# A change to a kernel

A Trainium2 kernel in raw Bass. Each change is traced through the code before it is run; then its result is given, and at the end why.

## The inputs

From the reference program:

~~~python
D_MODEL = 1024
BATCH = 1
SEQ = 256
DEPTH = 2
N_EVEN = (DEPTH + 1) // 2
N_ODD = DEPTH // 2
EPS = 1e-6
GLA_HEADS = 4
GLA_DK = 64
GLA_DV = 128
GLA_RANK = 16
GLA_TAU = 16.0
GLA_CHUNK = 64
GLA_QK = GLA_HEADS * GLA_DK
GLA_V = GLA_HEADS * GLA_DV
SWA_HEADS = 8
SWA_KV_HEADS = 2
SWA_HEAD_DIM = 64
SWA_GROUP = SWA_HEADS // SWA_KV_HEADS
WINDOW = 128
SWA_BLOCK = 128
SWA_Q = SWA_HEADS * SWA_HEAD_DIM
SWA_KV = SWA_KV_HEADS * SWA_HEAD_DIM
N_BUCKETS = 32
MAX_DISTANCE = 128
IN_SPLITS = (GLA_QK, GLA_QK, GLA_V, GLA_V, GLA_RANK, SWA_Q, SWA_KV, SWA_KV)
IN_COLS = GLA_QK + GLA_QK + GLA_V + GLA_V + GLA_RANK + SWA_Q + SWA_KV + SWA_KV
MIX_OUT = GLA_V + SWA_Q
POOL_WINDOWS = (2, 4, 8, 16)
POOL_GROUP = D_MODEL // 4
D_FF = 4 * D_MODEL
DEPTH_2 = 1
PLE_DIM = 256
MOBA_HEADS = 8
MOBA_HEAD_DIM = D_MODEL // 16
MOBA_WIDTH = MOBA_HEADS * MOBA_HEAD_DIM
MOBA_BLOCK = 256
MOBA_TOPK = 3
MOBA_Q_CHUNK = 64
RET_HEADS = 4
RET_HEAD_DIM = D_MODEL // 8
RET_CHUNK = 256
def setup_inputs(seed=0):
    out = dict(first_inputs(seed))
    for name, value in second_inputs(seed + 1).items():
        if name != "x":
            out[name + "_2"] = value
    return out
def setup_inputs(seed=0):
    import zlib
    import numpy as np
    out = dict(_drawn_inputs(seed))
    spreads = {}
    factors = {'gla_b_gate': 6.075,
     'gla_norm_w': 5.666,
     'attn_sinks': 8.0,
     'attn_norm_2': 3.161,
     'ret_norm_2': 7.448,
     'ffn_norm_2': 11.904,
     'conv_b_2': 31.371,
     'ple_norm_2': 200.0,
     'final_norm_2': 23.822,
     'p_2': 8.0,
     'w_ple_2': 8.0,
     'w_ple_gate_2': 8.0}
    for name, (base, spread) in spreads.items():
        noise = np.random.default_rng([zlib.crc32(name.encode()), seed]).standard_normal(out[name].shape)
        drawn = base * np.exp(spread * noise) if base else spread * noise
        out[name] = __import__('jax').numpy.asarray(drawn.astype(out[name].dtype))
    for name, factor in factors.items():
        out[name] = (out[name] * factor).astype(out[name].dtype)
    return out
~~~

## The kernel

This version passes the check below. Parts that the changes do not touch are left out, as marked.

~~~python
from contextlib import ExitStack
import concourse.bass as bass
from concourse import mybir
P = 128
F32 = mybir.dt.float32
F32R = mybir.dt.float32r
I32 = mybir.dt.int32
ALU = mybir.AluOpType
ACT = mybir.ActivationFunctionType
AX_X = mybir.AxisListType.X
S = 256
D = 1024
DT = D // P
COLS = 256
KT = 8
RAW = 4
# ... lines 17 to 27 left out
POOL_PAD = 16
N_ATTN, N_OUT = 0, 9
# ... lines 30 to 39 stand in the diff
V_RET, V_PSCALE, V_CONVB, V_GLAW, V_BGATE, V_CONVW, V_C = 168, 172, 180, 202, 203, 205, 271
V_ALL = 279
SQUARES = (4, 8, 16, None, 24, 24, 28, 36, 40)
ATT_UNITS = 8
ROOTS = "natural_log_exp_and_others"
def spread(ap, n):
    return bass.AP(ap.tensor, ap.offset, [list(ap.ap[0]), [0, n], *[list(x) for x in ap.ap[1:]]])
# ... lines 47 to 53 left out
def build(nc, x, c, norm_w, ada_w, ada_b, attn_w_in, gla_w_gate, gla_b_gate, gla_norm_w, attn_sinks,
# ... lines 55 to 69 left out
    w_ple = k_major(w_ple_2[0])
# ... lines 71 to 75 left out
    with ctx:
        def sb(name, shape, dt=F32, scope=ctx):
            return scope.enter_context(nc.sbuf_tensor(name, shape, dt))
        def sem(name):
            return ctx.enter_context(nc.semaphore(name))
        raw = [sb(f"raw{s}", [P, KT, COLS]) for s in range(RAW)]
        w_hi = [sb(f"w_hi{s}", [P, KT, COLS], F32R) for s in range(2)]
        w_lo = [sb(f"w_lo{s}", [P, KT, COLS], F32R) for s in range(2)]
# ... lines 84 to 86 left out
        e_hi = sb("e_hi", [P, DT, S], F32R)
        e_lo = sb("e_lo", [P, DT, S], F32R)
        e_rest = sb("e_rest", [P, 2, D])
        X = sb("X", [P, DT, S])
        h_hi = sb("h_hi", [P, DT, S], F32R)
        h_lo = sb("h_lo", [P, DT, S], F32R)
        HN = [sb(f"HN{s}", [P, 2, S]) for s in range(2)]
        sq_sum = sb("sq_sum", [P, 2, S])
        sq = sb("sq", [P, 2, S])
        ln_ms = sb("ln_ms", [P, S])
        rstd = sb("rstd", [P, S])
        ones = sb("ones", [P, P])
        eps6 = sb("eps6", [P, 1])
        eps5 = sb("eps5", [P, 1])
        one = sb("one", [P, 1])
        C = sb("C", [P, C_DECAY + 4 * POOL_PAD])
        V = sb("V", [P, V_ALL])
        c_silu = sb("c_silu", [P, DT])
        c_tmp = sb("c_tmp", [P, DT])
        MOD = sb("MOD", [P, 4, 3 * DT])
        GAIN = sb("GAIN", [P, 4, DT])
        part_sums = sb("part_sums", [P, DT])
# ... lines 109 to 115 stand in the diff
            Q4 = sb("Q4", [P, 4, S], F32, att)
            K4 = sb("K4", [P, 4, S], F32, att)
# ... lines 118 to 125 left out
            GG = sb("GG", [P, 4, S], F32, att)
# ... lines 127 to 143 left out
        with ExitStack() as gated:
            f_hi = sb("f_hi", [P, F2T, S], F32R, gated)
            f_lo = sb("f_lo", [P, F2T, S], F32R, gated)
# ... lines 147 to 160 stand in the diff
                 for n in range(6)]
        sums_of = (ada_acc, ada_acc, ada_acc, late_acc)
        GQ, GK, GZ, GA, GB, EB, ENB, KE = (
# ... lines 164 to 171 left out
        ident, anti = C[:, C_ID:C_ID + P], C[:, C_ANTI:C_ANTI + P]
# ... lines 173 to 177 left out
        OSQ, RO = BIAS[:, 0:4, :], BIAS[:, 4:8, :]
# ... lines 179 to 182 left out
        G = [ctx.enter_context(nc.psum_tensor(f"G{n}", [P, 512], F32)) for n in range(4)]
        A = [ctx.enter_context(nc.psum_tensor(f"A{n}", [P, 512], F32)) for n in range(4)]
        def halves(bank):
            return bank[:, :].rearrange("p (t s) -> p t s", t=2)
        def sems(*names):
            return [sem(n) for n in names]
        consts_in, vecs_in, x_in, small_in, glr_in, table_out, table_in, decay_in, p_in, out_done = sems(
            "consts_in", "vecs_in", "x_in", "small_in", "glr_in", "table_out", "table_in", "decay_in",
            "p_in", "out_done")
        raw_full = sems(*(f"raw_full{n}" for n in range(RAW)))
        ada_full = sems(*(f"ada_full{n}" for n in range(3)))
        early_full = sems(*(f"early_full{n}" for n in range(6)))
        hi_done, lo_done, block_used, ada_used = sems("hi_done", "lo_done", "block_used", "ada_used")
        g_free = sems(*(f"g_free{n}" for n in range(4)))
        a_full = sems(*(f"a_full{n}" for n in range(4)))
        a_free = sems(*(f"a_free{n}" for n in range(4)))
        down_half, down_free0, down_free1 = sems("down_half", "down_free0", "down_free1")
        dve_step, act_step, pe_step = sems("dve_step", "act_step", "pe_step")
        norm_ready, hhi_ready, h_ready, ssq_ready, rstd_ready, ms5_scaled = sems(
            "norm_ready", "hhi_ready", "h_ready", "ssq_ready", "rstd_ready", "ms5_scaled")
        e5_hi, e5_ready = sems("e5_hi", "e5_ready")
        pool_done = sem("pool_done")
        acc_clear, mod_ready, setup_ready, c_sigmoid = sems("acc_clear", "mod_ready", "setup_ready", "c_sigmoid")
        g_split, g_ready, max_ready, prob_ready, prob_scaled, mix_ready = sems(
            "g_split", "g_ready", "max_ready", "prob_ready", "prob_scaled", "mix_ready")
        z_ready, decay_ready, exp_ready, gla_ready, osq_ready, ors_ready = sems(
            "z_ready", "decay_ready", "exp_ready", "gla_ready", "osq_ready", "ors_ready")
        uhi_ready, u_ready, pool_normed, pool_shifted, pool_squared = sems(
# ... lines 211 to 218 stand in the diff
            uses[bank] += 1
        def take_attention(r, v):
            if v < ATT_UNITS:
                take(f"scores{r}{v}", v % 2)
            if 1 <= v <= ATT_UNITS:
                take(f"turned{r}{v - 1}", 2)
# ... lines 225 to 246 left out
        take("ds2", 2)
        take_attention(0, 9)
        take_each(("go0", 0), ("go1", 1), ("gm0", 2), ("gm1", 3),
                  ("scale1a", 3), ("scale1b", 0), ("shift1a", 1), ("shift1b", 3), ("ms1", 2), ("gate1a", 0),
                  ("gate1b", 1), ("scale2", 3), ("ms2", 2), ("shift2", 3), ("gate2", 0), ("scale3a", 3),
                  ("scale3b", 2), ("shift3a", 0), ("shift3b", 1), ("ms3", 3), ("gate3a", 2), ("gate3b", 3),
# ... lines 253 to 261 stand in the diff
                pe.wait_ge(a_free[bank], before)
            return A[bank]
        def bank_done(name, ins):
            ins.then_inc(a_full[USE[name][0]], 1)
        def bank_full(eng, name):
            bank, before = USE[name]
            eng.wait_ge(a_full[bank], before + 1)
            return A[bank]
        def bank_read(name, ins):
            ins.then_inc(a_free[USE[name][0]], 1)
        def bank_was_read(eng, name):
            bank, before = USE[name]
            eng.wait_ge(a_free[bank], before + 1)
        PARTS = ("shift", "scale", "gate")
# ... lines 276 to 282 stand in the diff
            def load(n, src, i=0):
                if n >= RAW:
                    sp.wait_ge(lo_done, n - RAW + 1 + i * 4)
                sp.dma_start(raw[n % RAW][:, 0:k_tiles(n), :], src).then_inc(raw_full[n % RAW], 16)
            with nc.allow_non_contiguous_dma(reason="weight blocks"):
                sp.dma_start(C[:, 0:C_DECAY], shape_consts[:, 0:C_DECAY]).then_inc(consts_in, 16)
                sp.dma_start(C[:, C_DECAY:], shape_consts[:, C_CNT:C_ALL]).then_inc(consts_in, 16)
                rows = [(norm_w.rearrange("l s (t p) -> (l s t) p", p=P), 32, 0, 0),
# ... lines 291 to 300 left out
                for r, count, slot, at in rows:
                    sp.dma_start(vrows[at:at + count, slot, :], r).then_inc(vecs_in, 16)
                sp.dma_start(x_rows, x[0].rearrange("(k p) d -> p k d", p=P)).then_inc(x_in, 16)
# ... lines 304 to 311 left out
                sp.dma_start(hankel[:, :, :],
                             bass.AP(scratch, 0, [[1, P], [HANKEL, HEADS], [1, S]])).then_inc(table_in, 16)
                for j, col in enumerate(ATTN_COLS):
                    if 1 <= j < RAW:
                        sp.wait_ge(ada_used, (14, 16, 17)[j - 1])
# ... lines 317 to 329 left out
                for j in range(14):
                    load(N_IN2 + j, w_in2[:, :, j * COLS:(j + 1) * COLS])
                    if j == 4:
# ... lines 333 to 338 stand in the diff
                    for j in range(4):
                        w = w_up2 if j % 2 == 0 else w_gate2
                        load(N_FFN + j, w[:, :, bass.ds(i * 2 * COLS + (j // 2) * COLS, COLS)], i)
                for j in (20, 21):
# ... lines 343 to 361 stand in the diff
        def _(pool):
            def load(m, slot, k, part):
                pool.dma_start(ada_raw[slot][:, :], ada[m][:, k, part * D:(part + 1) * D]).then_inc(
                    ada_full[slot], 16)
            for t in range(3 * DT):
# ... lines 367 to 369 left out
                if 3 <= t < 9:
                    pool.dma_start(early[t - 3], ada[0][:, k, part * D:(part + 1) * D]).then_inc(
# ... lines 372 to 400 left out
        def _(pe):
# ... lines 402 to 406 left out
            def block_ready(n, i=0):
                pe.wait_ge(lo_done, n + 1 + i * 4)
            def g_empty(u, i=0):
                if u >= 4:
                    pe.wait_ge(g_free[u % 4], u // 4 + i)
            def feature_tile(n, dst, cols, kts, hi, lo, start=True, stop=True, split=None):
                for a, (kb, ka) in enumerate(kts):
                    if split and a % 2 == 0:
                        pe.wait_ge(h_ready, 4 * SPLIT[split] + a // 2 + 1)
                    last = product(dst, w_hi[n % 2][:, kb, cols], w_lo[n % 2][:, kb, cols],
                                   hi[:, ka, :], lo[:, ka, :], start and a == 0, stop and a == len(kts) - 1)
                return last
            def feature_block(n, u, split=None, i=0, order=range(KT)):
                block_ready(n, i)
                g_empty(u, i)
                for m in range(2):
                    last = feature_tile(n, halves(G[u % 4])[:, m, :], slice(m * P, m * P + P),
                                        [(k, k) for k in order], h_hi, h_lo, split=split if m == 0 else None)
                last.then_inc(block_used, 1)
# ... lines 426 to 446 left out
            def token_tile(n, dst, k, cols):
                for t in range(KT):
                    toks = slice(k * P, k * P + P)
                    pe.matmul(dst, h_hi[:, t, toks], w_hi[n % 2][:, t, cols], start=t == 0, stop=False)
                    pe.matmul(dst, h_hi[:, t, toks], w_lo[n % 2][:, t, cols], start=False, stop=False)
                    last = pe.matmul(dst, h_lo[:, t, toks], w_hi[n % 2][:, t, cols], start=False,
                                     stop=t == KT - 1)
                return last
# ... lines 455 to 460 left out
            def mean_square(norm, squares=sq_sum):
                pe.wait_ge(ssq_ready, SQUARES[norm])
                dst = bank_empty(pe, f"ms{norm}")
                for m in range(2):
                    last = pe.matmul(dst[:, 0:S], ones[:, :], squares[:, m, :], start=m == 0, stop=m == 1)
                bank_done(f"ms{norm}", last)
# ... lines 467 to 707 left out
            for j in (1, 2):
# ... lines 709 to 713 left out
                last.then_inc(block_used, 1)
# ... lines 715 to 720 left out
            for j in range(3, 14):
                if j in (4, 5, 10, 11):
                    token_block(N_IN2 + j, U_IN2 + j)
                else:
                    feature_block(N_IN2 + j, U_IN2 + j, split="n5" if j == 3 else None)
                for v, blocks in ((0, (0, 2)), (2, (4,)), (4, (1, 3)), (6, (5,))):
                    if j - 3 == v:
                        for u in (U_IN2 + n for n in blocks):
                            pe.wait_ge(g_free[u % 4], u // 4 + 1)
# ... lines 730 to 735 stand in the diff
            retention_scores((2, 3))
            for h in range(4):
                m, e = h // 2, h % 2
                bank_was_read(pe, f"rs{h}")
                if e == 0:
                    dst = bank_empty(pe, f"ro{m}")
                pe.matmul(dst[:, e * S:e * S + S], V4r[:, 0, h * P:h * P + P], RS[h][:, 0:S],
                          start=True, stop=False, skip_group_check=True)
                last = pe.matmul(dst[:, e * S + P:e * S + S], V4r[:, 1, h * P:h * P + P], RS[h][:, S:S + P],
# ... lines 745 to 759 stand in the diff
                n, u = N_FFN + j, U_FFN + j
                block_ready(n, i)
                g_empty(u, i)
                for m in range(2):
# ... lines 764 to 769 stand in the diff
                for j in range(2, 6):
                    gated_block(j, i)
            for g in range(4):
                for j in range(3):
                    n = N_FDOWN + 3 * g + j
                    block_ready(n)
                    pe.wait_ge(f_ready, (4, 8, 11)[j])
                    for m in range(2):
                        if j == 0:
                            pe.wait_ge((down_free0, down_free1)[m], 11 + g)
                        last = feature_tile(n, A[m][:, 0:S], slice(m * P, m * P + P),
                                            [(k, KT * j + k) for k in range(FDOWN_KT[j])], f_hi, f_lo,
                                            start=j == 0, stop=j == 2)
# ... lines 783 to 829 stand in the diff
            ada_at = [0]
            def split_lo(n, i=0):
                k = k_tiles(n)
                dve.wait_ge(hi_done, n + 1 + i * 4)
                dve.tensor_tensor(w_lo[n % 2][:, 0:k, :], raw[n % RAW][:, 0:k, :],
                                  w_hi[n % 2][:, 0:k, :].bitcast(F32), ALU.subtract).then_inc(lo_done, 1)
# ... lines 836 to 898 left out
            def add_squares(t, first):
                into = sq_sum if first else sq
                ins = dve.tensor_tensor(into[:, :, :], X[:, t:t + 2, :], X[:, t:t + 2, :], ALU.mult)
                if not first:
                    chain(ins)
                    ins = dve.tensor_tensor(sq_sum[:, :, :], sq_sum[:, :, :], sq[:, :, :], ALU.add)
                ins.then_inc(ssq_ready, 1)
                ssq[0] += 1
                dve.wait_ge(ssq_ready, ssq[0])
# ... lines 908 to 954 left out
            def low_pair(split, p, src, position=None, shift=None):
                position = p if position is None else position
                dve.wait_ge(hhi_ready, 4 * SPLIT[split] + position + 1)
                hi = h_hi[:, 2 * p:2 * p + 2, :].bitcast(F32)
                if shift is None:
                    ins = dve.tensor_tensor(h_lo[:, 2 * p:2 * p + 2, :], src, hi, ALU.subtract)
                else:
                    for m in range(2):
                        ins = dve.scalar_tensor_tensor(out=h_lo[:, 2 * p + m, :], in0=src[:, m, :],
                                                       scalar=shift[:, 2 * p + m:2 * p + m + 1],
                                                       in1=hi[:, m, :], op0=ALU.add, op1=ALU.subtract)
                ins.then_inc(h_ready, 1)
# ... lines 967 to 1260 left out
            def divided(j, dst, scale):
                u = U_IN2 + j
                dve.wait_ge(block_used, N_IN2 + j + 1)
                dve.scalar_tensor_tensor(out=dst, in0=halves(G[u % 4]), scalar=scale, in1=spread(r45, 2),
                                         op0=ALU.mult, op1=ALU.mult).then_inc(g_free[u % 4], 1)
# ... lines 1266 to 1276 left out
            split_lo(N_IN2 + 4)
            for j in range(3, 13):
                attention(1, j - 3, N_IN2 + j + 2)
                if j < 11:
                    norm_in_place(j - 3, V[:, V_FINAL:V_FINAL + DT])
# ... lines 1282 to 1294 stand in the diff
                chain(dve.tensor_tensor(RG[:, 2 * m:2 * m + 2, :], RG[:, 2 * m:2 * m + 2, :],
                                        RT[:, 2 * m:2 * m + 2, :], ALU.mult))
            for m in range(2):
                src = bank_full(dve, f"rm{m}")
                o = GG[:, 2 * m:2 * m + 2, :]
                bank_read(f"rm{m}", dve.scalar_tensor_tensor(out=o, in0=halves(src), scalar=-1.0 / P, in1=o,
# ... lines 1301 to 1306 stand in the diff
                for e in range(2):
                    h = 2 * m + e
                    ins = dve.scalar_tensor_tensor(out=MIX[:, 4 + h, :], in0=GG[:, h, :],
                                                   scalar=V[:, V_RET + h:V_RET + h + 1], in1=RO[:, h, :],
                                                   op0=ALU.mult, op1=ALU.mult)
                chain(ins)
                dve.tensor_tensor(mix, mix, RG[:, 2 * m:2 * m + 2, :], ALU.mult).then_inc(mix_ready, 1)
# ... lines 1314 to 1319 stand in the diff
            for j in range(4):
                residual_pair(N_OUT2 + j, U_OUT2 + j, 2 * j, None)
                if j < 3:
                    split_lo(N_OUT2 + j + 2)
                dve.wait_ge(e6_hi, j + 1)
                for t in (2 * j, 2 * j + 1):
                    ins = low_scaled(t, e_hi, e_lo, V[:, V_FFN2:V_FFN2 + DT])
                ins.then_inc(e6_ready, 1)
            split_lo(N_OUT2 + 5)
            dve.wait_ge(rstd_ready, 7)
            clear_sums()
            dve.memset(UP[:, :, 0:2], 0.0)
            def gated_up(j, i=0):
                u = U_FFN + j
                dve.wait_ge(block_used, N_FFN + j + 1 + i * 4)
                dve.tensor_tensor(UP[:, :, 2:], halves(G[u % 4]), spread(rstd[:, :], 2), ALU.mult
                                  ).then_inc(g_free[u % 4], 1)
                dve.wait_ge(g_free[u % 4], u // 4 + 1 + i)
# ... lines 1338 to 1351 left out
            def gated_gate(j, i=0):
# ... lines 1353 to 1355 left out
                dve.tensor_tensor(GU[:, :, :], halves(G[u % 4]), GU[:, :, :], ALU.mult
                                  ).then_inc(g_free[u % 4], 1)
# ... lines 1358 to 1371 left out
            for g in range(4):
                for j in range(3):
                    if j < 2:
                        split_lo(N_FDOWN + 3 * g + j + 2)
# ... lines 1376 to 1415 stand in the diff
            def split_hi(n, i=0):
                k = k_tiles(n)
                act.wait_ge(raw_full[n % RAW], 16 * (n // RAW + 1) + i * 16)
                if n >= 2:
                    act.wait_ge(block_used, n - 1 + i * 4)
                act.activation(w_hi[n % 2][:, 0:k, :], raw[n % RAW][:, 0:k, :], ACT.Copy
                               ).then_inc(hi_done, 1)
            def root(norm):
                src = bank_full(act, f"ms{norm}")
                bank_read(f"ms{norm}", act.activation(ln_ms[:, :], src[:, 0:S], ACT.Ln, bias=eps6[:, 0:1],
                                                      scale=1.0 / D))
                bank_was_read(act, f"ms{norm}")
                act.activation(rstd[:, :], ln_ms[:, :], ACT.Exp, scale=-0.5).then_inc(rstd_ready, 1)
            def high_norm(split, shift=None, before_last=None):
                for p in range(4):
                    if p == 3 and before_last is not None:
                        split_hi(before_last)
                    act.wait_ge(norm_ready, 4 * NORMED[split] + p + 1)
# ... lines 1434 to 1436 left out
                    else:
                        for m in range(2):
                            t = 2 * p + m
                            ins = act.activation(h_hi[:, t, :], src[:, m, :], ACT.Identity,
                                                 bias=shift[:, t:t + 1])
# ... lines 1442 to 1445 left out
            def leave(n, u, dst, scale=1.0):
                act.wait_ge(block_used, n + 1)
                act.activation(dst, halves(G[u % 4]), ACT.Copy, scale=scale).then_inc(g_free[u % 4], 1)
# ... lines 1449 to 1452 left out
            def attention(r, v):
# ... lines 1454 to 1460 left out
                if v < ATT_UNITS:
                    hp, keys = v // 2, S if v % 2 else P
                    act.wait_ge(max_ready, ATT_UNITS * r + v + 1)
                    for e in range(2):
# ... lines 1465 to 1468 left out
                        ins = act.activation(PR[:, v % 2, e, 0:keys], SS[:, v % 2, e, 0:keys], ACT.Exp,
                                             bias=nm, accum_out=stat[:, v % 2, 4 + e:5 + e])
# ... lines 1471 to 1565 left out
            def mlp(layer):
# ... lines 1567 to 1581 left out
                with act.Fori(0, 4) as i:
                    for j in range(4):
                        if layer and j == 3:
                            for m in range(2):
                                act.wait_ge((down_free0, down_free1)[m], i + 7)
                                at = bass.ds(i * 2 + m, 1)
                                act.activation(e_hi[:, at, :].rearrange("p a s -> p (a s)"),
                                               X[:, at, :].rearrange("p a s -> p (a s)"), ACT.Identity,
                                               scale=gain5[:, at]).then_inc(e5_hi, 1)
# ... lines 1591 to 1594 left out
            for g in range(4):
                act.wait_ge(pool_normed, g + 1)
                for t in (2 * g, 2 * g + 1):
                    ins = act.activation(pad[0][:, t, POOL_PAD:], pad[0][:, t, POOL_PAD:], ACT.Identity,
                                         bias=MOD[:, 2, t:t + 1])
# ... lines 1600 to 1604 left out
            for g in range(4):
                u = U_POOL + g
                act.wait_ge(g_free[u % 4], u // 4 + 1)
# ... lines 1608 to 1617 left out
            act.activation(rstd5[:, :], ln_ms5[:, :], ACT.Exp, scale=-0.5).then_inc(rstd_ready, 1)
            split_hi(N_IN2 + 2)
            high_norm("n5", before_last=N_IN2 + 3)
            split_hi(N_IN2 + 4)
            outs = [(Q4[:, 0:2, :], 0.125), (Q4[:, 2:4, :], 0.125), (K4[:, 0:2, :], 1.0),
                    (K4[:, 2:4, :], 1.0), (V4[:, :, 0:S], 1.0), (V4[:, :, S:2 * S], 1.0),
                    (RQ[:, 0:2, :], 1.0), (RQ[:, 2:4, :], 1.0), (RK[:, 0:2, :], 128 ** -0.5),
                    (RK[:, 2:4, :], 128 ** -0.5), (V4r[:, :, 0:S], 1.0), (V4r[:, :, S:2 * S], 1.0)]
# ... lines 1626 to 1648 stand in the diff
                if j < 3:
                    split_hi(N_OUT2 + j + 2)
                u = U_OUT2 + j
                act.wait_ge(g_free[u % 4], u // 4 + 1)
                for t in (2 * j, 2 * j + 1):
                    ins = high_scaled(t, e_hi, V[:, V_FFN2:V_FFN2 + DT])
                ins.then_inc(e6_hi, 1)
# ... lines 1656 to 1658 left out
            def gated_gate(j, i=0):
# ... lines 1660 to 1662 left out
                act.wait_ge(g_free[u % 4], u // 4 + 1 + i)
                at = bass.ds(i * 4 + 2 * p, 2)
                act.activation(f_hi[:, at, :], GU[:, :, :], ACT.Copy).then_inc(fhi_ready, 1)
            for j in range(2):
                split_hi(N_FFN + j + 2)
            gated_gate(1)
            with act.Fori(0, 5) as i:
                for j in range(2, 6):
                    split_hi(N_FFN + j + 2, i)
# ... lines 1672 to 1714 stand in the diff
        'conv_w_2', 'conv_b_2', 'w_down_2', 'ple_norm_2', 'w_ple_2', 'w_ple_gate_2', 'final_norm_2']
_OUTS = [((1, 256, 1024), 'float32')]
# ... lines 1717 to 1757 left out
~~~

## The check

Each version is built for the chip and then run in the instruction-level simulator with its race detector on. The run must end, and the outputs must be finite and agree with the reference within bounds. A version can fail by a data race, a semaphore race, a deadlock, NaN or inf, wrong values, a read of memory that it has not written, or a refusal by the build. The simulator fills memory that was never written with NaN and refuses most reads of bytes that still belong to an earlier tile. The race detector takes semaphore waits and drains, with what follows from them, as order. Queue order serves between TensorE's matmuls and transposes, except in the row-tile case below; on another engine it does not order a compute instruction's write after an earlier compute instruction's read, whatever the distance. It also counts as data races, when nothing orders them, two engines on one PSUM bank and 32-partition quadrant, reads included; two matmuls from different row tiles of one tiling mode into one bank and quadrant; and two Pool instructions in which different Q7 cores both read or both write the same 16 partitions, the cores being counted from each operand's start partition. A wait on an engine's compute instruction covers its earlier compute instructions. Most reads of SBUF or PSUM bytes last written under another tensor's name are refused, padding included.

## Change 1, to the kernel above

~~~diff
--- before.py
+++ after.py
@@ -30,10 +30,10 @@
 N_UP = (13, 46)
 N_DOWN = (29, 62)
 N_POOL = 45
-N_IN2, N_OUT2, N_FFN, N_FDOWN, N_PLE, N_PLEG = 78, 92, 96, 118, 130, 131
+N_IN2, N_PLE, N_OUT2, N_FFN, N_FDOWN, N_PLEG = 78, 92, 93, 97, 119, 131
 N_ALL = 135
 FDOWN_KT = (8, 8, 6)
-U_POOL, U_UP, U_IN2, U_OUT2, U_FFN, U_PLE, U_PLEG = 29, (13, 33), 49, 63, 67, 89, 93
+U_POOL, U_UP, U_IN2, U_PLE, U_OUT2, U_FFN, U_PLEG = 29, (13, 33), 49, 63, 67, 71, 93
 C_ID, C_ANTI, C_HOT, C_MASK, C_DIST, C_DECAY, C_CNT = 0, 128, 256, 384, 512, 768, 1792
 C_ALL = C_CNT + 4 * POOL_PAD
 V_NORM, V_ADAB, V_FINAL, V_ATTN2, V_FFN2, V_PLE2, V_FINAL2 = 0, 32, 128, 136, 144, 152, 160
@@ -109,7 +109,8 @@
         gate_ps = sb("gate_ps", [P, DT])
         final_sq = sb("final_sq", [P, DT])
         gain5 = sb("gain5", [P, DT])
-        t_ln, t_rstd = sb("t_ln", [P, 2]), sb("t_rstd", [P, 2])
+        t_ln, t_rstd, t_ms, t_rstd7 = (sb(n, [P, 2]) for n in ("t_ln", "t_rstd", "t_ms", "t_rstd7"))
+        tok_sq = sb("tok_sq", [P, 2, 4])
         with ExitStack() as att:
             MIX = sb("MIX", [P, DT, S], F32, att)
             BIAS = sb("BIAS", [P, HEADS, S], F32, att)
@@ -147,14 +148,12 @@
             UP = sb("UP", [P, 2, 2 + S], F32, gated)
             CV = sb("CV", [P, 2, S], F32, gated)
             GU = sb("GU", [P, 2, S], F32, gated)
-            PE8 = sb("PE8", [P, DT, S], F32, gated)
-            SG = sb("SG", [P, 2, S], F32, gated)
-            p_hi = sb("p_hi", [P, 2, S], F32R, gated)
-            p_lo = sb("p_lo", [P, 2, S], F32R, gated)
-            p_rows = sb("p_rows", [P, 2, S], F32, gated)
-            p_t = SG
+            x_tok = sb("x_tok", [P, 2, D], F32, gated)
             orow = sb("orow", [P, 2, D], F32, gated)
+            FIN2 = sb("FIN2", [P, D], F32, gated)
         relu = HN
+        p_rows, p_hi, p_lo, ple = HN[0], e_hi[:, 0:2, :], e_lo[:, 0:2, :], e_rest
+        SG = HN
         pool_squares = (sq_sum, sq, *HN)
         ln_ms5, rstd5 = sq[:, 0, :], sq[:, 1, :]
         early = [raw[1 + n // 2][:, 4 * (n % 2):4 * (n % 2) + 4, :].rearrange("p k n -> p (k n)")
@@ -211,8 +210,9 @@
             "uhi_ready", "u_ready", "pool_normed", "pool_shifted", "pool_squared")
         conv_ready, gelu_ready, fhi_ready, f_ready = sems("conv_ready", "gelu_ready", "fhi_ready", "f_ready")
         e6_hi, e6_ready, x_ready, sg_ready = sems("e6_hi", "e6_ready", "x_ready", "sg_ready")
-        phi_ready, p_ready, fin_ready, token_ms, token_rstd, rows_dve, rows_act = sems(
-            "phi_ready", "p_ready", "fin_ready", "token_ms", "token_rstd", "rows_dve", "rows_act")
+        phi_ready, ple_done, token_ms, token_rstd, rows_dve, rows_act = sems(
+            "phi_ready", "ple_done", "token_ms", "token_rstd", "rows_dve", "rows_act")
+        fin2_in, gate_half, row_ready, row_squared = sems("fin2_in", "gate_half", "row_ready", "row_squared")
         USE, uses = {}, [0] * 4
         def take(name, bank):
             USE[name] = (bank, uses[bank])
@@ -253,9 +253,10 @@
                   ("ms4", 2), ("ms5", 3))
         for v in range(ATT_UNITS + 2):
             take_attention(1, v)
+        take("pt", 2)
         take_each(*((f"rs{h}", h % 2) for h in range(4)))
         take_each(("ro0", 2), ("ro1", 3), ("rm0", 0), ("rm1", 1), ("rv0", 2), ("rv1", 3), ("ms6", 2),
-                  ("ms7", 2), ("pt", 3), ("out0", 0), ("out1", 1), ("out2", 2), ("out3", 3))
+                  ("rows0", 2), ("rows1", 3), ("rows2", 2), ("ms7", 3), ("rows3", 2))
         def bank_empty(pe, name):
             bank, before = USE[name]
             if before:
@@ -276,7 +277,7 @@
         SPLIT = {"n0": 0, "mix0": 1, "n1": 2, "pool": 3, "n3": 4, "n5": 5, "mix1": 6, "n7": 7}
         NORMED = {"n0": 0, "n1": 1, "pool": 2, "n3": 3, "n5": 4}
         def k_tiles(n):
-            return FDOWN_KT[(n - N_FDOWN) % 3] if N_FDOWN <= n < N_PLE else KT
+            return FDOWN_KT[(n - N_FDOWN) % 3] if N_FDOWN <= n < N_PLEG else KT
         block = ctx.enter_context(nc.Block())
         @block.sync
         def _(sp):
@@ -333,6 +334,13 @@
                         sp.wait_ge(h_ready, 4 * SPLIT["n5"] + 1)
                         sp.dma_start(DECAY, shape_consts[:, C_DECAY:C_CNT].rearrange(
                             "p (h s) -> p h s", h=4)).then_inc(decay_in, 16)
+                    if j == 5:
+                        sp.wait_ge(h_ready, 4 * SPLIT["n5"] + 4)
+                        sp.dma_start(p_rows[:, :, :], p_2[0, 0].rearrange("(k p) d -> p k d", p=P)
+                                     ).then_inc(p_in, 16)
+                sp.wait_ge(lo_done, N_PLE - RAW + 1)
+                sp.dma_start(raw[N_PLE % RAW][:, :, :].rearrange("p (k g) n -> p k (g n)", k=2), w_ple
+                             ).then_inc(raw_full[N_PLE % RAW], 16)
                 for j in range(4):
                     load(N_OUT2 + j, w_out2[:, :, j * COLS:(j + 1) * COLS])
                 with sp.Fori(0, 5) as i:
@@ -343,19 +351,16 @@
                     w = w_up2 if j % 2 == 0 else w_gate2
                     load(N_FFN + j, w[:, :, 10 * COLS:11 * COLS])
                 sp.wait_ge(e6_ready, 4)
-                sp.dma_start(p_rows[:, :, :], p_2[0, 0].rearrange("(k p) d -> p k d", p=P)).then_inc(p_in, 16)
+                sp.dma_start(FIN2[:, :], bass.AP(final_norm_2.tensor, final_norm_2.offset, [[0, P], [1, D]])
+                             ).then_inc(fin2_in, 16)
                 for g in range(4):
                     for j in range(3):
                         load(N_FDOWN + 3 * g + j,
                              w_down2[:, j * KT:j * KT + FDOWN_KT[j], g * COLS:(g + 1) * COLS])
-                sp.wait_ge(lo_done, N_PLE - RAW + 1)
-                sp.dma_start(raw[N_PLE % RAW][:, :, :].rearrange("p (k g) n -> p k (g n)", k=2), w_ple
-                             ).then_inc(raw_full[N_PLE % RAW], 16)
                 for j in range(4):
                     load(N_PLEG + j, w_pleg[:, :, j * COLS:(j + 1) * COLS])
-                for k in range(2):
-                    sp.wait_ge(rows_dve, k + 1)
-                    sp.wait_ge(rows_act, k + 1)
+                for k, done in ((1, rows_dve), (0, rows_act)):
+                    sp.wait_ge(done, 1)
                     sp.dma_start(out[0, k * P:(k + 1) * P, :], orow[:, k, :]).then_inc(out_done, 16)
                 sp.wait_ge(out_done, 32)
         @block.gpsimd
@@ -730,6 +735,13 @@
                 if j < 13:
                     attention(1, j - 3)
                 if j == 12:
+                    pe.wait_ge(p_in, 16)
+                    dst = bank_empty(pe, "pt")
+                    for t in range(2):
+                        for k in range(2):
+                            last = pe.transpose(dst[:, t * S + k * P:t * S + k * P + P],
+                                                p_rows[:, k, t * P:t * P + P], ident)
+                    bank_done("pt", last)
                     for u in range(U_IN2 + 8, U_IN2 + 12):
                         pe.wait_ge(g_free[u % 4], u // 4 + 1)
                     retention_scores((0, 1))
@@ -745,15 +757,33 @@
                                  start=False, stop=True, skip_group_check=True)
                 if e == 1:
                     bank_done(f"ro{m}", last)
-            for name, src in (("rm", GG), ("rv", OSQ)):
-                for m in range(2):
-                    if name == "rm":
-                        bank_was_read(pe, f"ro{m}")
-                    else:
-                        pe.wait_ge(osq_ready, 2 + m + 1)
-                    dst = bank_empty(pe, f"{name}{m}")
-                    bank_done(f"{name}{m}", pe.matmul(halves(dst), ones[:, :], src[:, 2 * m:2 * m + 2, :],
-                                                      start=True, stop=True))
+            def ple_group(g):
+                if g == 0:
+                    bank_was_read(pe, "pt")
+                    block_ready(N_PLE)
+                g_empty(U_PLE + g)
+                for k in range(2):
+                    o = halves(G[(U_PLE + g) % 4])[:, k, :]
+                    toks = slice(k * P, k * P + P)
+                    for t in range(2):
+                        wh, wl = w_hi[N_PLE % 2][:, 4 * t + g, :], w_lo[N_PLE % 2][:, 4 * t + g, :]
+                        pe.matmul(o, p_hi[:, t, toks], wh, start=t == 0, stop=False)
+                        pe.matmul(o, p_hi[:, t, toks], wl, start=False, stop=False)
+                        last = pe.matmul(o, p_lo[:, t, toks], wh, start=False, stop=t == 1)
+                last.then_inc(ple_done if g < 3 else block_used, 1)
+            for m in range(2):
+                bank_was_read(pe, f"ro{m}")
+                dst = bank_empty(pe, f"rm{m}")
+                bank_done(f"rm{m}", pe.matmul(halves(dst), ones[:, :], GG[:, 2 * m:2 * m + 2, :],
+                                              start=True, stop=True))
+            ple_group(0)
+            for m in range(2):
+                pe.wait_ge(osq_ready, 2 + m + 1)
+                dst = bank_empty(pe, f"rv{m}")
+                bank_done(f"rv{m}", pe.matmul(halves(dst), ones[:, :], OSQ[:, 2 * m:2 * m + 2, :],
+                                              start=True, stop=True))
+            for g in range(1, 4):
+                ple_group(g)
             for j in range(4):
                 feature_block(N_OUT2 + j, U_OUT2 + j, split="mix1" if j == 0 else None)
             def gated_block(j, i=0):
@@ -764,6 +794,14 @@
                     last = feature_tile(n, halves(G[u % 4])[:, m, :], slice(m * P, m * P + P),
                                         [(k, k) for k in range(KT)], e_hi, e_lo)
                 last.then_inc(block_used, 1)
+            def turn_rows(q):
+                pe.wait_ge(x_ready, 2 * q + 2)
+                dst = bank_empty(pe, f"rows{q}")
+                for k in range(2):
+                    for t in range(2):
+                        at = (2 * k + t) * P
+                        last = pe.transpose(dst[:, at:at + P], X[:, 2 * q + t, k * P:k * P + P], ident)
+                bank_done(f"rows{q}", last)
             early_block(N_FFN, U_FFN, e6_ready, (1, 2, 3, 4), ((6,),))
             gated_block(1)
             with pe.Fori(0, 5) as i:
@@ -783,47 +821,43 @@
                         if m == 0 and j == 2:
                             last.then_inc(down_half, 1)
                     last.then_inc(block_used, 1)
-                if g == 0:
-                    pe.wait_ge(p_in, 16)
-                    dst = bank_empty(pe, "pt")
-                    for t in range(2):
-                        for k in range(2):
-                            last = pe.transpose(dst[:, t * S + k * P:t * S + k * P + P],
-                                                p_rows[:, k, t * P:t * P + P], ident)
-                    bank_done("pt", last)
-            pe.wait_ge(p_ready, 1)
-            block_ready(N_PLE)
-            for g in range(4):
-                g_empty(U_PLE + g)
-                for m in range(2):
-                    last = feature_tile(N_PLE, halves(G[(U_PLE + g) % 4])[:, m, :], slice(m * P, m * P + P),
-                                        [(g, 0), (4 + g, 1)], p_hi, p_lo)
-                if g == 1:
-                    mean_square(7)
-            last.then_inc(block_used, 1)
-            def turn_out(q):
-                pe.wait_ge(fin_ready, q + 1)
-                dst = bank_empty(pe, f"out{q}")
+                    if j == 0 and g:
+                        turn_rows(g - 1)
+            def gate_block(j):
+                n = N_PLEG + j
+                block_ready(n)
                 for k in range(2):
-                    for t in range(2):
-                        at = (2 * k + t) * P
-                        last = pe.transpose(dst[:, at:at + P], X[:, 2 * q + t, k * P:k * P + P], ident)
-                bank_done(f"out{q}", last)
-            for j in range(4):
-                feature_block(N_PLEG + j, U_PLEG + j, split="n7" if j == 0 else None)
-                if j == 2:
-                    turn_out(0)
-            turn_out(1)
-            turn_out(2)
-            u = U_PLEG + 4
-            pe.wait_ge(ssq_ready, SQUARES[8])
-            g_empty(u)
+                    u = U_PLEG + 2 * j + k
+                    g_empty(u)
+                    last = token_tile(n, G[u % 4][:, 0:COLS], k, slice(0, COLS))
+                    last.then_inc(block_used if k else gate_half, 1)
+            n = N_PLEG
+            block_ready(n)
             for k in range(2):
-                for m in range(2):
-                    last = pe.matmul(G[u % 4][:, k:k + 1], sq_sum[:, m, k * P:k * P + P], ones[:, 0:1],
-                                     start=m == 0, stop=m == 1)
-            last.then_inc(token_ms, 1)
-            turn_out(3)
+                g_empty(U_PLEG + k)
+            for ks in (range(6), range(6, 8)):
+                for k in range(2):
+                    toks = slice(k * P, k * P + P)
+                    for t in ks:
+                        if k == 0 and t % 2 == 0:
+                            pe.wait_ge(h_ready, 4 * SPLIT["n7"] + t // 2 + 1)
+                        o, wh, wl = G[(U_PLEG + k) % 4][:, 0:COLS], w_hi[n % 2][:, t, :], w_lo[n % 2][:, t, :]
+                        pe.matmul(o, h_hi[:, t, toks], wh, start=t == 0, stop=False)
+                        pe.matmul(o, h_hi[:, t, toks], wl, start=False, stop=False)
+                        last = pe.matmul(o, h_lo[:, t, toks], wh, start=False, stop=t == 7)
+                    if ks[-1] == 7:
+                        last.then_inc(block_used if k else gate_half, 1)
+                if ks[0] == 0:
+                    pe.wait_ge(ssq_ready, SQUARES[7])
+                    sums = bank_empty(pe, "ms7")
+                    for k in range(2):
+                        for m in range(2):
+                            last = pe.matmul(sums[:, k:k + 1], sq_sum[:, m, k * P:k * P + P], ones[:, 0:1],
+                                             start=m == 0, stop=m == 1)
+                    bank_done("ms7", last)
+            turn_rows(3)
+            for j in range(1, 4):
+                gate_block(j)
         @block.vector
         def _(dve):
             chain = Chain(dve, dve_step)
@@ -1282,13 +1316,14 @@
             dve.wait_ge(decay_in, 16)
             for h in range(4):
                 if h == 2:
-                    split_lo(N_IN2 + 15)
+                    dve.wait_ge(phi_ready, 1)
+                    src = bank_full(dve, "pt")
+                    ins = dve.tensor_tensor(p_lo, halves(src), p_hi.bitcast(F32), ALU.subtract)
+                    bank_read("pt", ins)
                 src = bank_full(dve, f"rs{h}")
                 dve.tensor_tensor(RS[h][:, 0:S], src[:, 0:S], DECAY[:, h, :], ALU.mult)
                 bank_read(f"rs{h}", dve.tensor_tensor(RS[h][:, S:S + P], src[:, S:S + P], DECAY[:, h, 0:P],
                                                       ALU.mult))
-            for p in range(2):
-                low_pair("mix1", p, MIX[:, 2 * p:2 * p + 2, :])
             for m in range(2):
                 u = U_IN2 + 12 + m
                 dve.wait_ge(g_free[u % 4], u // 4 + 1)
@@ -1301,6 +1336,9 @@
                                                              op0=ALU.mult, op1=ALU.add))
                 bank_was_read(dve, f"rm{m}")
                 dve.tensor_tensor(OSQ[:, 2 * m:2 * m + 2, :], o, o, ALU.mult).then_inc(osq_ready, 1)
+            for p in range(2):
+                low_pair("mix1", p, MIX[:, 2 * p:2 * p + 2, :])
+            split_lo(N_OUT2)
             for m in range(2):
                 dve.wait_ge(ors_ready, 2 + m + 1)
                 mix = MIX[:, 4 + 2 * m:6 + 2 * m, :]
@@ -1314,6 +1352,7 @@
                 dve.wait_ge(mix_ready, 2 + m + 1)
             for m in range(2):
                 low_pair("mix1", 2 + m, MIX[:, 4 + 2 * m:6 + 2 * m, :])
+            split_lo(N_OUT2 + 1)
             def low_scaled(t, hi, lo, gain):
                 return dve.scalar_tensor_tensor(out=lo[:, t, :], in0=X[:, t, :], scalar=gain[:, t:t + 1],
                                                 in1=hi[:, t, :].bitcast(F32), op0=ALU.mult, op1=ALU.subtract)
@@ -1376,40 +1415,33 @@
                 for m in range(2):
                     residual_tile(2, N_FDOWN + 3 * g + 2, g, m, None)
                     ssq[0] += 1
-                split_lo(N_FDOWN + 3 * g + 4)
+                if g < 3:
+                    split_lo(N_FDOWN + 3 * g + 4)
                 dve.wait_ge(hhi_ready, 4 * SPLIT["n7"] + g + 1)
                 for t in (2 * g, 2 * g + 1):
                     ins = low_scaled(t, h_hi, h_lo, V[:, V_PLE2:V_PLE2 + DT])
                 ins.then_inc(h_ready, 1)
-                if g == 0:
-                    dve.wait_ge(phi_ready, 1)
-                    dve.tensor_tensor(p_lo[:, :, :], p_t[:, :, :], p_hi[:, :, :].bitcast(F32), ALU.subtract
-                                      ).then_inc(p_ready, 1)
-            split_lo(N_PLE + 2)
-            dve.wait_ge(rstd_ready, 8)
+                if g == 3:
+                    split_lo(N_PLEG + 1)
+            dve.wait_ge(fin2_in, 16)
             for j in range(4):
+                cols = slice(j * COLS, (j + 1) * COLS)
+                for k in range(2):
+                    gate = SG[j % 2][:, k, :]
+                    dve.wait_ge(sg_ready, 2 * j + k + 1)
+                    chain(dve.tensor_tensor(gate, gate, ple[:, k, cols], ALU.mult))
+                    dve.tensor_tensor(x_tok[:, k, cols], x_tok[:, k, cols], gate, ALU.add
+                                      ).then_inc(row_ready, 1)
+                    dve.wait_ge(row_ready, 2 * j + k + 1)
+                    ins = dve.tensor_tensor(orow[:, k, cols], x_tok[:, k, cols], FIN2[:, cols], ALU.mult)
                 if j < 2:
                     split_lo(N_PLEG + j + 2)
-                u = U_PLEG + j
-                dve.wait_ge(block_used, N_PLEG + j + 1)
-                dve.tensor_tensor(HN[j % 2][:, :, :], halves(G[u % 4]), spread(rstd[:, :], 2), ALU.mult
-                                  ).then_inc(g_free[u % 4], 1)
-                dve.wait_ge(sg_ready, j + 1)
-                chain(dve.tensor_tensor(SG[:, :, :], SG[:, :, :], PE8[:, 2 * j:2 * j + 2, :], ALU.mult))
-                chain(dve.tensor_tensor(X[:, 2 * j:2 * j + 2, :], X[:, 2 * j:2 * j + 2, :], SG[:, :, :],
-                                        ALU.add))
-                add_squares(2 * j, j == 0)
-                for t in (2 * j, 2 * j + 1):
-                    ins = dve.tensor_scalar(X[:, t, :], X[:, t, :], V[:, V_FINAL2 + t:V_FINAL2 + t + 1], None,
-                                            ALU.mult)
-                ins.then_inc(fin_ready, 1)
+            chain(ins)
+            dve.wait_ge(row_squared, 8)
+            dve.tensor_reduce(t_ms[:, :], tok_sq[:, :, :], AX_X, ALU.add).then_inc(token_ms, 1)
             dve.wait_ge(token_rstd, 1)
-            for k in range(2):
-                for q in (2, 3):
-                    src = bank_full(dve, f"out{q}")
-                    ins = dve.tensor_scalar(orow[:, k, 2 * q * P:2 * (q + 1) * P], halves(src)[:, k, :],
-                                            t_rstd[:, k:k + 1], None, ALU.mult)
-                ins.then_inc(rows_dve, 1)
+            dve.tensor_scalar(orow[:, 1, :], orow[:, 1, :], t_rstd[:, 1:2], None, ALU.mult
+                              ).then_inc(rows_dve, 1)
         @block.scalar
         def _(act):
             chain = Chain(act, act_step)
@@ -1626,23 +1658,41 @@
             for j in range(3, 14):
                 if j < 12:
                     leave(N_IN2 + j, U_IN2 + j, *outs[j])
-                split_hi(N_IN2 + j + 2)
+                if j < 13:
+                    split_hi(N_IN2 + j + 2)
                 if j >= 12:
                     a = 2 * (j - 12)
                     silu_parts(N_IN2 + j, U_IN2 + j, RT[:, a:a + 2, :], RG[:, a:a + 2, :])
                 if 3 <= j < 12:
                     attention(1, j - 3)
+                if j == 12:
+                    src = bank_full(act, "pt")
+                    act.activation(p_hi, halves(src), ACT.Copy).then_inc(phi_ready, 1)
+            split_hi(N_OUT2)
+            for m in range(2):
+                src = bank_full(act, f"ro{m}")
+                bank_read(f"ro{m}", act.activation(GG[:, 2 * m:2 * m + 2, :], halves(src), ACT.Copy))
             act.preload_act_table_set(ROOTS)
             bank_was_read(act, "att_out17")
             for p in range(2):
                 high_mix(p)
-            for m in range(2):
-                src = bank_full(act, f"ro{m}")
-                bank_read(f"ro{m}", act.activation(GG[:, 2 * m:2 * m + 2, :], halves(src), ACT.Copy))
+            def leave_ple(g):
+                u = U_PLE + g
+                if g < 3:
+                    act.wait_ge(ple_done, g + 1)
+                else:
+                    act.wait_ge(block_used, N_PLE + 1)
+                act.activation(ple[:, :, g * COLS:(g + 1) * COLS], halves(G[u % 4]), ACT.Copy
+                               ).then_inc(g_free[u % 4], 1)
+            leave_ple(0)
             head_roots(("rv0", "rv1"), eps5)
+            leave_ple(1)
             for m in range(2):
                 act.wait_ge(mix_ready, 2 + m + 1)
                 high_mix(2 + m)
+            split_hi(N_OUT2 + 1)
+            leave_ple(2)
+            leave_ple(3)
             def high_scaled(t, hi, gain):
                 return act.activation(hi[:, t, :], X[:, t, :], ACT.Identity, scale=gain[:, t:t + 1])
             for j in range(4):
@@ -1672,43 +1722,62 @@
                     if j % 2:
                         gated_gate(j, i)
             act.preload_act_table_set(ROOTS)
+            def leave_rows(q):
+                src = bank_full(act, f"rows{q}")
+                bank_read(f"rows{q}", act.activation(x_tok[:, :, 2 * q * P:2 * (q + 1) * P], halves(src),
+                                                     ACT.Copy))
             for g in range(4):
                 for j in range(3):
                     split_hi(N_FDOWN + 3 * g + j + 2)
+                    if j == 0 and g:
+                        leave_rows(g - 1)
                 act.wait_ge(x_ready, 2 * g + 2)
                 for t in (2 * g, 2 * g + 1):
                     ins = high_scaled(t, h_hi, V[:, V_PLE2:V_PLE2 + DT])
                 ins.then_inc(hhi_ready, 1)
-                if g == 0:
-                    src = bank_full(act, "pt")
-                    bank_read("pt", act.activation(p_t[:, :, :], halves(src), ACT.Copy))
-                    bank_was_read(act, "pt")
-                    act.activation(p_hi[:, :, :], p_t[:, :, :], ACT.Copy).then_inc(phi_ready, 1)
-            root(7)
+            def token_roots(src, dst):
+                chain(act.activation(t_ln[:, :], src, ACT.Ln, bias=eps6[:, 0:1], scale=1.0 / D))
+                return act.activation(dst[:, :], t_ln[:, :], ACT.Exp, scale=-0.5)
+            src = bank_full(act, "ms7")
+            ins = token_roots(src[:, 0:2], t_rstd7)
+            bank_read("ms7", ins)
+            bank_was_read(act, "ms7")
             act.preload_act_table(ACT.Sigmoid)
-            split_hi(N_PLE + 2)
-            for g in range(4):
-                leave(N_PLE, U_PLE + g, PE8[:, 2 * g:2 * g + 2, :])
+            def gate(j, k):
+                u = U_PLEG + 2 * j + k
+                if k:
+                    act.wait_ge(block_used, N_PLEG + j + 1)
+                else:
+                    act.wait_ge(gate_half, j + 1)
+                    if j >= 2:
+                        act.wait_ge(row_ready, 2 * (j - 1))
+                act.activation(SG[j % 2][:, k, :], G[u % 4][:, 0:COLS], ACT.Sigmoid,
+                               scale=t_rstd7[:, k:k + 1]).then_inc(sg_ready, 1)
+            def square(j, k):
+                act.wait_ge(row_ready, 2 * j + k + 1)
+                act.activation(sq[:, k, :], x_tok[:, k, j * COLS:(j + 1) * COLS], ACT.Square,
+                               accum_out=tok_sq[:, k, j:j + 1]).then_inc(row_squared, 1)
             for j in range(4):
+                gate(j, 0)
+                if j == 0:
+                    gate(0, 1)
+                    leave_rows(3)
+                else:
+                    if j == 3:
+                        square(3, 0)
+                    gate(j, 1)
                 if j < 2:
                     split_hi(N_PLEG + j + 2)
-                u = U_PLEG + j
-                act.wait_ge(g_free[u % 4], u // 4 + 1)
-                if j:
-                    act.wait_ge(ssq_ready, SQUARES[7] + j)
-                act.activation(SG[:, :, :], HN[j % 2][:, :, :], ACT.Sigmoid).then_inc(sg_ready, 1)
-            act.preload_act_table_set(ROOTS)
+                if j == 3:
+                    act.preload_act_table_set(ROOTS)
+                else:
+                    square(j, 0)
+                square(j, 1)
             act.wait_ge(token_ms, 1)
-            chain(act.activation(t_ln[:, :], G[(U_PLEG + 4) % 4][:, 0:2], ACT.Ln, bias=eps6[:, 0:1],
-                                 scale=1.0 / D))
-            act.activation(t_rstd[:, :], t_ln[:, :], ACT.Exp, scale=-0.5).then_inc(token_rstd, 1)
+            token_roots(t_ms[:, :], t_rstd).then_inc(token_rstd, 1)
             act.wait_ge(token_rstd, 1)
-            for k in range(2):
-                for q in (0, 1):
-                    src = bank_full(act, f"out{q}")
-                    ins = act.activation(orow[:, k, 2 * q * P:2 * (q + 1) * P], halves(src)[:, k, :],
-                                         ACT.Identity, scale=t_rstd[:, k:k + 1])
-                ins.then_inc(rows_act, 1)
+            act.activation(orow[:, 0, :], orow[:, 0, :], ACT.Identity, scale=t_rstd[:, 0:1]
+                           ).then_inc(rows_act, 1)
 _INS = ['x', 'c', 'norm_w', 'ada_w', 'ada_b', 'attn_w_in', 'gla_w_gate', 'gla_b_gate', 'gla_norm_w',
         'attn_sinks', 'attn_w_out', 'rel_bias', 'pool_w', 'pool_scale', 'mlp_w1', 'mlp_w2', 'final_norm_w',
         'p_2', 'attn_norm_2', 'w_in_2', 'ret_norm_2', 'w_out_2', 'ffn_norm_2', 'w_up_2', 'w_gate_2',
~~~

### Trace

1. Hunks in order.
 - Constants: N_PLE=92, N_OUT2=93, N_FFN=97, N_FDOWN=119, N_PLEG=131; U_PLE=63, U_OUT2=67, U_FFN=71, U_PLEG=93.
 - Tiles: small `t_ms`, `t_rstd7`, `tok_sq`; `gated` loses PE8, SG, p_hi, p_lo, p_rows and gains `x_tok`, `FIN2`. Aliases: p_rows=HN[0], p_hi/p_lo in e_hi/e_lo, ple=e_rest, SG=HN.
 - Semaphores: `ple_done`, `fin2_in`, `gate_half`, `row_ready`, `row_squared` added; p_ready and fin_ready gone.
 - Bank table: `pt` on bank 2 before `rs`, `rows0..3` on 2,3,2,2, `ms7` on 3.
 - `k_tiles` bound becomes N_PLEG.
 - SP: p and w_ple loads move earlier, FIN2 load, output order.
 - PE: `pt` at j==12, `ple_group`, `turn_rows`, token-major gate blocks.
 - DVE: p_lo, moved splits, row-wise tail. ACT: matching changes and `gate`/`square`.

2. Block numbering. IN2 is 78..91, PLE 92, OUT2 93..96, FFN 97..118, FDOWN 119..130, PLEG 131..134, so N_ALL=135 holds. `k_tiles(131)` is 8. G uses: IN2 49..62, PLE 63..66, OUT2 67..70, FFN 71..92, PLEG 93..100. Dense, with no overlap.

3. Space. `gated` drops 8192+4×2048=16384 bytes and gains 8192+4096=12288, so it shrinks. Persistent growth is 8+8+32 bytes before padding. Closed.

4. p load into HN[0]. SP waits `h_ready, 4 * SPLIT["n5"] + 4` = 24, the last n5 low pair, which follows the reads of the normalised source on DVE, and by `hhi_ready` on ACT. Whether a left-out helper touches HN later is not printed. PE waits `p_in` 16 before transposing. ACT writes p_hi after `bank_full(act, "pt")`, which covers the earlier PE reads of e_hi; DVE writes p_lo after `phi_ready` and `bank_full`. ACT and DVE reads of bank 2 are ordered by `phi_ready`, so there is no bank collision there.

5. Does the split order deadlock around PLE? ACT splits 92 at j=12, with `block_used` 91, and DVE splits it through `attention(1, 12 - 3, N_IN2 + 14)`. ACT splits 93 after the loop on `block_used` 92 (block 91). DVE at h==2 needs `phi_ready`, issued by ACT at j==12 after `pt`; PE issues `pt` before the retention scores. PE's `ro0` on bank 2 waits for DVE's `bank_read("pt", ins)`. No cycle.

6. PLE groups. `g_empty(63)` needs g_free[3]≥15, from u=59; 64, 65 and 66 need u=60, 61 and 62, all left by ACT in the IN2 loop. ACT's `split_hi(N_OUT2 + 1)` =94 waits `block_used` 93, given by `ple_group(3)`, which needs no `leave_ple`. Each `leave_ple` increments g_free, so `g_empty(67)` finds g_free[3]≥16. Within a bank the k=0 group ends before k=1 starts; the Trainium skill's PSUM page says a new start clears bits and not data, so the first half survives. Closed.

7. e_hi reuse in the FFN. ACT's `high_scaled` follows `leave_ple(3)` on `block_used` 93, so PE has read p_hi. DVE's read of p_hi precedes its later g_free increments, which ACT awaits. Closed.

8. Row turns. `turn_rows(g-1)` for g=1,2,3 waits `x_ready` 2, 4, 6, available from the previous residual. Banks 2,3,2: `rows2` waits for `rows0` to be read by `leave_rows(0)`. `ms7` on bank 3 waits for `rows1`; `rows3` waits for `rows2`. ACT issues `leave_rows(g-1)` after a split needing only block (g,0), which precedes the turn. Layout: dst column (2k+t)*128 matches `halves(src)` as [k, 256]. Closed.

9. FIN2. Its DMA waits `e6_ready` 4, after the DVE, ACT and PE work on the attention scope that it overlays; DVE waits `fin2_in` 16 before the product. Closed.

10. First gate block. PE calls `g_empty(93)` and `g_empty(94)`: g_free[1]≥23 and g_free[2]≥23. FFN use 89 is loop j=2, i=4, base u=73: the DVE/ACT waits give 73//4+1+4=23 for g_free[1]. Use 90 gives 74//4+1+4=23 for g_free[2]. Both met. The two open groups are in banks G1 and G2, `ms7` in A3, so no start clears another group's bits.

11. Later gate blocks: who frees the G banks? `gate_block(j)` runs `u = U_PLEG + 2 * j + k` and `g_empty(u)`, that is `pe.wait_ge(g_free[u % 4], u // 4 + i)`.
 - j=1: u=95, g_free[3]≥23: use 91 (base 75, i=4) gives 75//4+1+4=23. u=96, g_free[0]≥24: use 92 (base 76, i=4) gives 19+1+4=24. Both pass.
 - j=2, k=0: u=97, bank 1, needs g_free[1]≥24. The 24th increment would have to come from the reader of u=93.
 - The reader of u=93 is ACT `gate(0, 0)`: `act.activation(SG[j % 2][:, k, :], G[u % 4][:, 0:COLS], ACT.Sigmoid, ...).then_inc(sg_ready, 1)`. It increments sg_ready only.

12. Does anything else raise g_free[1] after u=89? The old DVE tail had `).then_inc(g_free[u % 4], 1)` after its HN product for each of N_PLEG+j; that block is removed. The new DVE tail increments row_ready, token_ms and rows_dve, and lo_done and dve_step through `split_lo` and `chain`. The new ACT tail increments sg_ready, row_squared, token_rstd, rows_act and the A-bank a_free through `bank_read`, and hi_done and act_step through `split_hi` and `chain`. `leave` for PLE is replaced by `leave_ple`, whose increments belong to 63..66. These tails are printed through their ends. Could an earlier left-out use give a spare increment? The printed convention is one per use: consumers wait `u // 4 + 1` after their own read, and uses are dense from 49 to 92. The removed code waited for 24 at `u = U_PLEG + 4` =97 and had use 93 supply it. No spare is visible.

13. Consequence. PE finishes uses 93..96 and stops at `g_empty(97)` with g_free[1]=23 against 24. Then `gate_half` stays at 2 and ACT `gate(2, 0)` waits for 3 for ever. `row_ready` stops at 4, `row_squared` at 4 against DVE's 8, so token_ms, rows_dve and rows_act never come and SP waits on `rows_dve`. PE's order relative to sg_ready is not used anywhere in `gate_block`.

14. Remaining tail, briefly. ACT overwrites SG[j%2] for j≥2 only after `row_ready` 2(j-1): j=2 waits 2, the j=0 rows. The add that raises row_ready follows DVE's read of gate. `sq[:, k, :]` is written as scratch by ACT alone, after the SQUARES[7] work on DVE, which row_ready follows. `t_ln` is chained. No earlier race appears in these lines.

15. Weighing. The addressing, bank table and block counts close. The missing release of G banks 93 and 94 blocks PE on every schedule, at block 133, before any output row is stored. Left-out lines leave small room for an earlier race on HN or e_rest, but nothing printed shows one. The forecast is a hang in the final gate stage.

Verdict before the run: it deadlocks (chance of passing: 4 in 100).

### Result

The version deadlocked.

~~~text
DeadlockException: Deadlock detected!
simulate(): machine quiescent with 52 timeline(s) still parked — deadlock:
  core 0 I-388: parked on SemWait { wait: SyncWait { sync_type: semaphore, id: 187, ant_name: Some("rows_dve"), wait_mode: sem_ge_imm, wait_value: Some(1), wait_reg: None }, receive_overhead_ns: 0 }
  core 0 I-4797: parked on SemWait { wait: SyncWait { sync_type: semaphore, id: 128, ant_name: Some("g_free1"), wait_mode: sem_ge_imm, wait_value: Some(24), wait_reg: None }, receive_overhead_ns: 29 }
~~~

## Trying a fix

Steps 11 to 13 found this: PE is parked on `g_free1` at 24, the `g_empty(97)` of `gate_block(2)`, since ACT's `gate(0, 0)` raises only `sg_ready`; SP's `rows_dve` at 1 follows. PE must instead await `sg_ready` at `u - U_PLEG - 3`, also for 98 to 100.

~~~diff
--- before.py
+++ after.py
@@ -829,5 +829,8 @@
                 for k in range(2):
                     u = U_PLEG + 2 * j + k
-                    g_empty(u)
+                    if j < 2:
+                        g_empty(u)
+                    else:
+                        pe.wait_ge(sg_ready, u - U_PLEG - 3)
                     last = token_tile(n, G[u % 4][:, 0:COLS], k, slice(0, COLS))
                     last.then_inc(block_used if k else gate_half, 1)
~~~

Uses 97 to 100 now wait for `sg_ready` 1 to 4, raised by the ACT reads of uses 93 to 96 in the same banks. Those reads need only blocks 131 and 132, so no cycle forms, and ACT's increments keep their order. Uses 95 and 96 keep their met `g_free` waits. The unrun row-wise tail could still hide a race or wrong values, though its printed waits pair up. Chance of passing: 85 in 100.

The patched version passed the check.

The run confirms that the repaired wait ends the hang; the patched version was not run on a chip. It is a cure: each wait names the one read it needs, and no overlap is given up. "PE must instead await" is too strong, since `gate` could supply the `g_free` release itself. "Need only blocks 131 and 132" is false: `gate(1, 0)` also follows `square(0, 1)`, hence `act.wait_ge(row_ready, 2 * j + k + 1)`. That count of 2 comes from the DVE adds for j=0, which wait for `sg_ready` 1 and 2 and not for uses 97 to 100, so there is still no cycle.

## Why change 1 failed

A PSUM bank's quadrant that another engine reads may be rewritten only after its last read, so here the next writer needs a wait that is ordered after that read and whose count some instruction reaches. In this code `g_empty` is that wait, and it counts one `g_free` increment for each use of the bank. Before the change, the DVE product that read each gate bank ended in `.then_inc(g_free[u % 4], 1)`, which kept that count complete. A chip would hang too (not run): the semaphore wait is in the program and no instruction satisfies it.

The trace in hindsight. The forecast was right, by the right cause. Steps 11 to 13 decided it, and they hold. Step 4 left a later use of HN to left-out lines, and step 12 inferred from the counting convention that no spare release exists. The deadlock settles the second. The patched version keeps the same HN aliases and passes, which settles the first as far as the checker goes.

To carry over. When a change replaces the instruction that reads a PSUM bank, check that the new reader, or an instruction ordered after its read, still increments the semaphore on which the bank's next writer waits, or move that wait to a semaphore raised by the new reader or after it, as the patch does. Count to the first reuse, since early uses can pass on older releases.
